# A change to a kernel

A Trainium2 kernel in raw Bass. Each change is traced through the code before it is run; then its result is given, and at the end why.

## The inputs

From the reference program:

~~~python
D_MODEL = 1024
BATCH = 1
SEQ = 256
DEPTH = 2
N_CONV_LAYERS = DEPTH // 2
N_ATTN_LAYERS = DEPTH - N_CONV_LAYERS
CONV_WIDTH = 3
HEAD_DIM = 64
N_HEADS = D_MODEL // HEAD_DIM
BRANCHES = ((128, 1), (512, 4), (2048, 16))
N_BRANCHES = len(BRANCHES)
Q_WIDTH = N_BRANCHES * N_HEADS * HEAD_DIM
D_FF = -(-8 * D_MODEL // (3 * 256)) * 256
ROPE_THETA = 10000.0
RMS_EPS = 1e-6
NEG_INF = -1e30
DEPTH_2 = 1
ATTN_HEADS = 8
HEAD_DIM_2 = D_MODEL // 16
ATTN_WIDTH = ATTN_HEADS * HEAD_DIM_2
ROPE_DIM = HEAD_DIM_2 // 4
ROPE_THETA_2 = 500000.0
MOBA_BLOCK = 256
MOBA_TOP_K = 3
QUERY_CHUNK = 64
POOL_WINDOWS = (2, 4, 8, 16)
POOL_GROUPS = len(POOL_WINDOWS)
POOL_WIDTH = D_MODEL // 2
POOL_GROUP_DIM = POOL_WIDTH // POOL_GROUPS
N_BRANCHES_2 = 2
IN_WIDTH = 3 * ATTN_WIDTH + POOL_WIDTH + N_BRANCHES_2 * D_MODEL
D_FF_2 = 2816
EPS = 1e-6
NEG_INF_2 = -1e30
_drawn_inputs = setup_inputs
def setup_inputs(seed=0):
    out = dict(first_inputs(seed))
    for name, value in second_inputs(seed + 1).items():
        if name != "x":
            out[name + "_2"] = value
    return out
def setup_inputs(seed=0):
    import zlib
    import numpy as np
    out = dict(_drawn_inputs(seed))
    spreads = {}
    factors = {'norm_mix_g_2': 8.0,
     'b_gate_2': 6.418,
     'q_norm_g_2': 8.0,
     'k_norm_g_2': 8.0,
     'pool_scale_2': 2.897,
     'norm_ffn_g_2': 7.173,
     'conv_b_2': 7.83}
    for name, (base, spread) in spreads.items():
        noise = np.random.default_rng([zlib.crc32(name.encode()), seed]).standard_normal(out[name].shape)
        drawn = base * np.exp(spread * noise) if base else spread * noise
        out[name] = __import__('jax').numpy.asarray(drawn.astype(out[name].dtype))
    for name, factor in factors.items():
        out[name] = (out[name] * factor).astype(out[name].dtype)
    return out
~~~

## The kernel

This version passes the check below. Parts that the changes do not touch are left out, as marked.

~~~python
from contextlib import ExitStack
import numpy as np
import concourse.bass as bass
from concourse import mybir
F32 = mybir.dt.float32
F32R = mybir.dt.float32r
BF16 = mybir.dt.bfloat16
I32 = mybir.dt.int32
ALU = mybir.AluOpType
ACT = mybir.ActivationFunctionType
AX = mybir.AxisListType
ds = bass.ds
P = 128
D = 1024
T = 256
KD = D // P
DFF = 2816
KF = DFF // P
HD = 64
# ... lines 20 to 23 left out
QSCALE = HD ** -0.5
BRANCHES = ((128, 1), (512, 4), (2048, 16))
# ... lines 26 to 37 left out
    def __init__(self, name, count, kt, cols, pieces, loops=0, empty_last=False, banked=True):
        self.name, self.count, self.cols, self.pieces = name, count, cols, pieces
        self.kts = kt if isinstance(kt, tuple) else (kt,) * 4
        self.kt = self.kts[0]
# ... lines 42 to 51 left out
    def n(self, j, i):
        return i * 4 + (self.n0 + j)
    def n2(self, j, i):
        return i * 8 + 2 * (self.n0 + j)
def build(nc, a, out):
# ... lines 57 to 59 left out
    with ctx:
# ... lines 61 to 118 left out
        m_hi = at("m_hi", [P, KD, T], F32R, e)
        kT = at("kT", [P, 3, T], F32, e + 8192)
        qT = at("qT", [P, 3, T], F32, e + 11264)
        v_tok = at("v_tok", [P, 2, 3 * P], F32, e + 14336)
        rope_a = at("rope_a", [P, 2, 3 * P], F32, e + 17408)
        m_lo = at("m_lo", [P, KD, T], F32R, e + 22528)
        prob = at("prob", [P, 2304], F32, e + 30720)
# ... lines 126 to 149 left out
        ps = ctx.enter_context(nc.psum_tensor("ps", [P, 8, 512], F32))
        flat = ps[:].rearrange("p b c -> p (b c)")
# ... lines 152 to 201 left out
        for ph in phases:
# ... lines 203 to 216 left out
        product_done = sem("product_done")
# ... lines 218 to 244 left out
        tile_a_done = sem("tile_a_done")
        bank_scored = sem("bank_scored")
        roped = sem("roped")
        qk_turned = sem("qk_turned")
        qk_stored = sem("qk_stored")
# ... lines 250 to 257 left out
        head_done = sem("head_done")
        o_stored = sem("o_stored")
        o_hi, o_split = sem("o_hi"), sem("o_split")
# ... lines 261 to 266 left out
        def slot(t, s, ph, j=0):
# ... lines 268 to 270 left out
        class Chain:
# ... lines 272 to 277 left out
            def enter(self, i, per, first=0):
                self.i, self.per, self.start = i, per, self.count
                self.count -= first * per
                self.first = first
            def leave(self, times):
                got = self.count + self.first * self.per - self.start
                assert got == self.per, (got, self.per)
                self.count = self.start + self.per * times
                self.i = None
# ... lines 287 to 303 left out
        after = {"conv_out": 1, "down0": 2, "w_o": 3, "down1": 4, "w_out2": 5, "down2": 6}
# ... lines 305 to 333 left out
        rcol = small[:, 50:52]
# ... lines 335 to 340 left out
        def run(eng, ph, body, chain=None, per=0, peel=0):
# ... lines 342 to 356 left out
        def wait_emptied(eng, ph, j, i, back=0):
# ... lines 358 to 381 left out
        def ahead(ph, j, i, split, by):
            if isinstance(i, int):
                n = ph.n0 + 4 * i + j + by
                if n < TOTAL and chunk_at[n] is not None:
                    p2, l2 = chunk_at[n]
                    split(p2, l2 % 4, l2 // 4)
            else:
                split(ph, (j + by) % 4, i + (j + by) // 4)
        N_CONST = 16 * (sum(len(g) for g in VECS[1:]) + 3)
        TILE_BANK, TILE_BANK_0 = (0, 1, 2, 0, 1, 2), (0, 1, 2, 3, 4, 5)
        S_AT = ((3 * 512, 5 * 512), (4 * 512, 6 * 512 + 256))
        S_ORDER = ((0, 0, 0), (1, 1, 0), (0, 0, 1), (0, 0, 2), (1, 0, 0), (0, 1, 0), (1, 0, 1), (1, 0, 2), (0, 1, 1),
                   (1, 1, 1), (0, 1, 2), (1, 1, 2))
        PT_AT = ((384, 0), (1152, 1920))
        TURNS = 4 * 8
        HEADS, PAIRS = 16, 8
        PAIR_S, PAIR_O = (4, 6), 5
        SOFT2 = ((2, 4, 6, 10), (32, 34, 36, 38))
        def load_vectors(eng, g, signal):
# ... lines 401 to 412 left out
        def _(sp):
# ... lines 414 to 449 left out
            for ph in phases:
                if ph.name in ("down0", "down1"):
                    load_post(after[ph.name])
                if ph.name == "up1":
# ... lines 454 to 457 left out
                    for w, src in enumerate(("q_norm_g_2", "k_norm_g_2")):
                        sp.dma_start(g_qk[:, w, :], a[src].broadcast_to([P, HD])).then_inc(hybrid_in, 16)
# ... lines 460 to 478 left out
        def _(pe):
            def ready(ph, j, i, bank=True):
                pe.wait_ge(lo_ready, ph.n2(j, i) + 2)
                n = ph.n0 + j + (4 * i if isinstance(i, int) else 0)
                if bank and (used[n] > 0 or not isinstance(i, int)):
                    pe.wait_ge(emptied[n % 4], used[n] if isinstance(i, int) else i + used[n])
            def feature_major(ph, j, hi, lo, bank=None, kt=None, k0=0, signal=True, tile=None, middle=None):
# ... lines 486 to 488 left out
                kt = ph.kt if kt is None else kt
# ... lines 490 to 502 left out
            def feature_major_first(ph, j, hi, lo, bi):
# ... lines 504 to 506 left out
                for part in range(2):
                    k0, k1 = ph.part(j, part)
                    pe.wait_ge(hi_ready, ph.n2(j, 0) + part + 1)
                    for k in range(k0, k1):
                        pe.wait_ge(norm_hi, norm_count(bi, 0, 0, k))
                        for m, (c, o) in enumerate(outs):
                            nc.tensor.matmul(o, wh[:, k, c], hi[:, k, :], start=(k == 0 and m == 0), stop=False,
                                             skip_group_check=True)
# ... lines 515 to 519 left out
                    for k in range(k0, k1):
                        for c, o in outs:
                            ins = nc.tensor.matmul(o, wl[:, k, c], hi[:, k, :], start=False, stop=(k == KD - 1),
                                                   skip_group_check=True)
# ... lines 524 to 550 left out
            def tokens_high(ph, j, t, ks, bank, hi, bi, k0=0):
# ... lines 552 to 554 left out
                for k in ks:
                    pe.wait_ge(norm_hi, norm_count(bi, t, 0, k0 + k))
                    nc.tensor.matmul(o, hi[:, k0 + k, tok(t)], wh[:, k, :], start=(k0 + k == 0), stop=False,
                                     skip_group_check=True)
                    nc.tensor.matmul(o, hi[:, k0 + k, tok(t)], wl[:, k, :], start=False, stop=False,
                                     skip_group_check=True)
            def tokens_hi_weights(ph, j, t, ks, bank, hi, lo, bi, r, k0=0, between=None):
                wh, o = slot(w_hi, (ph.n0 + j) % 4, ph, j % 4), ps[:, bank, 0:ph.cols]
                pe.wait_ge(hi_ready, ph.n2(j, 0) + 2)
                for k in ks:
                    pe.wait_ge(norm_hi, norm_count(bi, t, r, k0 + k))
                    nc.tensor.matmul(o, hi[:, k0 + k, tok(t)], wh[:, k, :], start=(k0 + k == 0), stop=False,
                                     skip_group_check=True)
                if between:
                    between()
                for k in ks:
                    pe.wait_ge(norm_split, norm_count(bi, t, r, k0 + k))
                    nc.tensor.matmul(o, lo[:, k0 + k, tok(t)], wh[:, k, :], start=False, stop=False,
                                     skip_group_check=True)
            def tokens_lo_weights(ph, j, t, ks, bank, hi, k0=0):
                wl, o = slot(w_lo, (ph.n0 + j) % 4, ph, j % 4), ps[:, bank, 0:ph.cols]
                pe.wait_ge(lo_ready, ph.n2(j, 0) + 2)
                for k in ks:
                    ins = nc.tensor.matmul(o, hi[:, k0 + k, tok(t)], wl[:, k, :], start=False, stop=(k == ks[-1]),
                                           skip_group_check=True)
                return ins
            def tokens_low(ph, j, t, ks, bank, lo, bi, k0=0):
# ... lines 582 to 584 left out
                for k in ks:
                    pe.wait_ge(norm_split, norm_count(bi, t, 0, k0 + k))
                    ins = nc.tensor.matmul(o, lo[:, k0 + k, tok(t)], wh[:, k, :], start=False, stop=(k0 + k == KD - 1),
                                           skip_group_check=True)
# ... lines 589 to 649 left out
            def turn_probs(src, at_, n):
                for kt in range(2):
                    for g in range(n):
                        for qt in range(kt, 2):
                            s0 = g * P if qt == 0 else n * P + g * 256 + kt * P
                            d0 = at_ + (g * 256 + qt * P if kt == 0 else n * 256 + g * P)
                            ins = nc.tensor.transpose(flat[:, d0:d0 + P], src[:, s0:s0 + P], ident[:])
                ins.then_inc(prob_turned, 1)
            def attn_step(i, project, attend):
                ph, q = by_name["qkv"], i - 1
                first = isinstance(i, int) and i == 0
                tail = isinstance(i, int) and i == 8
                banks = TILE_BANK_0 if first else TILE_BANK
# ... lines 663 to 670 stand in the diff
                        o0 = S_AT[hh][qt] + g * w
                        if (hh, qt, g) == (0, 1, 2):
                            pe.wait_ge(bank_scored, q + 1)
                        ins = nc.tensor.matmul(flat[:, o0:o0 + w], qT[f, g, tok(qt)], kT[f, g, 0:w], start=True, stop=True,
                                               skip_group_check=True)
                        if (hh, qt, g) == (1, 1, 0):
                            ins.then_inc(bank_scored, 1)
                        if (qt, g) == (1, 2):
                            ins.then_inc(scored, 1)
                def turn_p():
                    pe.wait_ge(max_set, q * 2 + 2)
                    for hh in range(2):
                        pe.wait_ge(prob_set, q * 2 + (hh + 1))
                        for g in range(3):
                            for kt, qt in ((0, 0), (0, 1), (1, 1)):
                                s0 = hh * 1152 + (g * P if qt == 0 else 384 + g * T + kt * P)
# ... lines 687 to 695 stand in the diff
                                f = slice(hh * HD, (hh + 1) * HD)
                                c = PT_AT[hh][kt] + (g * T + qt * P if kt == 0 else g * P)
                                ins = nc.tensor.matmul(ps[f, 3 + qt, 384:512], v_tok[:, kt, g * P + hh * HD:g * P + (hh + 1) * HD],
                                                       prob[:, c:c + P], start=(g == 0 and kt == 0),
                                                       stop=(g == 2 and kt == qt), skip_group_check=True)
                    ins.then_inc(head_done, 1)
                def turn(n):
                    pe.wait_ge(roped, i * 4 + (n + 1))
                    for g in range(3):
                        ins = nc.tensor.transpose(ps[:, banks[n], g * P:(g + 1) * P], rope_a[:, n % 2, g * P:(g + 1) * P],
                                                  ident[:])
                    ins.then_inc(qk_turned, 1)
                def out_tiles(j, t, ks, first=False, last=False):
                    return tokens(by_name["w_o"], j, t, ks, Y_BANK[3][t][j % 2], m_hi, m_lo, k0=j // 2 * 4, first=first,
                                  last=last)
                if first:
                    ready(ph, 0, i, bank=False)
                    tokens_high(ph, 0, 0, range(KD), banks[0], m_hi, 2)
                    turn_x(2, 1, 0)
                    tokens_low(ph, 0, 0, range(4), banks[0], m_lo, 2)
                    turn_x(2, 1, 1)
                    tokens_low(ph, 0, 0, range(4, KD), banks[0], m_lo, 2).then_inc(tile_a_done, 1)
                    tokens_hi_weights(ph, 1, 0, range(KD), banks[2], x_hi, x_lo, 2, 1)
                    tokens_lo_weights(ph, 1, 0, range(KD), banks[2], x_hi).then_inc(tile_a_done, 1)
                    tokens_high(ph, 0, 1, range(KD), banks[1], m_hi, 2)
                    tokens_low(ph, 0, 1, range(KD), banks[1], m_lo, 2).then_inc(product_done, 1)
                    token_major(ph, 1, 1, banks[3], x_hi, x_lo, signal=1, tile=tile_in(2, 1, 1))
                    ready(ph, 2, i, bank=False)
                    token_major(ph, 2, 0, banks[4], x_hi, x_lo, signal=1, done=tile_a_done)
                    turn(0)
                    turn(1)
                    token_major(ph, 2, 1, banks[5], x_hi, x_lo, signal=2)
# ... lines 728 to 733 stand in the diff
                    pe.wait_ge(v_stored, 8)
                    pe.wait_ge(lo_ready, w.n2(0, 0) + 2)
                    out_tiles(0, 0, range(4), first=True)
                    out_tiles(0, 1, range(4), first=True).then_inc(product_done, 1)
                    pe.wait_ge(lo_ready, w.n2(2, 0) + 1)
# ... lines 739 to 750 stand in the diff
                    ready(ph, 1, i, bank=False)
                    pe.wait_ge(v_stored, i)
                    token_major(ph, 1, 0, banks[2], x_hi, x_lo, signal=1, done=tile_a_done)
                    turn_p()
# ... lines 755 to 761 stand in the diff
                    token_major(ph, 2, 0, banks[4], x_hi, x_lo, signal=1, done=tile_a_done)
                    turn(3)
                    pe.wait_ge(qk_stored, i * 4 + 3)
                    token_major(ph, 2, 1, banks[5], x_hi, x_lo, signal=2)
# ... lines 766 to 773 left out
            def pair_scores(r):
                if r > 0:
                    pe.wait_ge(prob_stored, PAIRS + 2 * r)
                for qt in range(2):
                    c, w = tok(qt), P * (qt + 1)
# ... lines 779 to 788 left out
            def pair_values(r):
                pe.wait_ge(prob_stored, PAIRS + 2 * r + 2)
                if r > 0:
                    pe.wait_ge(o_split, 8 + r)
                for kt in range(2):
                    for hh in range(2):
# ... lines 795 to 798 left out
                        if kt == 1:
                            ins.then_inc(head_done, 1)
# ... lines 801 to 805 left out
            def emit(ph):
# ... lines 807 to 882 left out
                elif name in ("conv_out", "w_out2"):
# ... lines 884 to 887 left out
                    if name == "conv_out":
# ... lines 889 to 894 left out
                        tokens(ph, 2, 0, range(4), bank[0][0], hi, lo, k0=4, last=True, tile=tile).then_inc(y_done, 1)
                        ready(ph, 3, 0, bank=False)
                        tokens(ph, 3, 0, range(4), bank[0][1], hi, lo, k0=4, last=True).then_inc(y_done, 1)
                        tokens(ph, 2, 1, range(4), bank[1][0], hi, lo, k0=4, last=True).then_inc(product_done, 1)
# ... lines 899 to 901 left out
                        tokens(ph, 3, 1, range(1, 4), bank[1][1], hi, lo, k0=4, last=True).then_inc(product_done, 1)
                    else:
# ... lines 904 to 916 left out
                        tokens(ph, 3, 0, range(4), bank[0][1], hi, lo, k0=4, last=True).then_inc(y_done, 1)
# ... lines 918 to 920 left out
                        tokens(ph, 3, 1, range(4), bank[1][1], hi, lo, k0=4, last=True).then_inc(product_done, 1)
                elif name in ("down0", "down1", "down2"):
                    bi, bank = after[name], Y_BANK[after[name]]
                    tile = tiles_of(unit0["up" + name[-1]], 2)
                    for l in range(6):
                        half, j = l // 4, l % 4
                        ready(ph, j, half, bank=False)
                        for t in range(2):
                            ins = tokens(ph, l, t, range(DOWN_KT[j]), bank[t][half], a_hi, a_lo, k0=DOWN_K0[j],
                                         first=(j == 0), last=(j == 3), tile=tile if half == 0 and t == 0 else None)
# ... lines 931 to 936 left out
                    for l in (6, 7):
                        ready(ph, l % 4, 1, bank=False)
                        ins = tokens(ph, l, 0, range(5), bank[0][1], a_hi, a_lo, k0=DOWN_K0[l % 4], last=(l == 7))
# ... lines 940 to 944 left out
                    if name != "down2":
                        turn_x(bi, 0, 1)
                    tokens(ph, 7, 1, range(5), bank[1][1], a_hi, a_lo, k0=DOWN_K0[3], last=True).then_inc(product_done, 1)
# ... lines 948 to 961 stand in the diff
                    pe.wait_ge(o_split, KD)
                    out_tiles(1, 1, range(4), first=True).then_inc(product_done, 1)
                    for j in (2, 3):
                        out_tiles(j, 0, range(3, 4), last=True).then_inc(y_done, 1)
                    out_tiles(2, 1, range(4), last=True).then_inc(product_done, 1)
# ... lines 967 to 969 left out
                    out_tiles(3, 1, range(1, 4), last=True).then_inc(product_done, 1)
                elif name == "qkv2a":
# ... lines 972 to 984 left out
                    tokens(ph, 1, 1, range(KD), 4 + b1, x_hi, x_lo, first=True, last=True).then_inc(product_done, 1)
# ... lines 986 to 1016 left out
                elif name == "branches":
# ... lines 1018 to 1020 left out
                    pe.wait_ge(o_split, 8 + 4)
# ... lines 1022 to 1028 left out
        def _(act):
            def split(ph, j, i, parts=(0, 1)):
                n, s = ph.n(j, i), (ph.n0 + j) % 4
                for part in parts:
                    r, src = raw_slot(ph, j, part)
                    act.wait_ge(raw_in[r], raw_level(ph, j, i, part))
                    if part == 0 and (not isinstance(i, int) or n >= 4):
                        act.wait_ge(product_done, n - 3)
                    a, b = ph.part(j, part)
                    nc.scalar.activation(w_hi[:, s, a * ph.cols:b * ph.cols], src, ACT.Copy)\
                        .then_inc(hi_ready, 3 if part and ph.empty_last and j == 2 else 1)
            def high(bi, t, r, k):
                name, c = bounds[bi][1][r]
                dst = m_hi if bi == 2 and r == 0 else x_hi
                nc.scalar.activation(dst[:, k, tok(t)], ps[:, TURN_BANK[bi][t][k // 4], k % 4 * P:(k % 4 + 1) * P],
                                     ACT.Identity, scale=v(name, c + k)).then_inc(norm_hi, 1)
            def high_pair(bi, k, bank):
                name, c = bounds[bi][1][0]
                nc.scalar.activation(x_hi[:, k, :], ps[:, bank, k % 2 * T:(k % 2 + 1) * T], ACT.Identity,
                                     scale=v(name, c + k)).then_inc(norm_hi, 1)
# ... lines 1049 to 1054 left out
            def root_y(bi, t):
                act.wait_ge(y_squared, y_count(bi, t, 1))
                act.wait_ge(bias_set, 2 * (bi - 1) + t + 1)
                nc.scalar.activation(small[:, 70 + t:71 + t], small[:, 66 + t:67 + t], ACT.Sqrt,
                                     bias=small[:, 68 + t:69 + t], scale=1.0 / D).then_inc(y_rooted, 1)
# ... lines 1060 to 1064 left out
            def root_h(bi, t):
                act.wait_ge(h_squared, 2 * bi + t + 1)
                nc.scalar.activation(small[:, 48 + t:49 + t], small[:, 74 + t:75 + t], ACT.Sqrt, bias=small[:, 0:1],
                                     scale=1.0 / D).then_inc(h_rooted, 1)
# ... lines 1069 to 1130 left out
            def hidden_high(ph, u, p, i):
                act.wait_ge(act_turned, u + (pair0[ph.name] + 1))
                nc.scalar.activation(a_hi[:, ds(i * 4 + 2 * p, 2), :], ps[:, 4 + p, :].rearrange("p (m t) -> p m t", m=2),
                                     ACT.Copy).then_inc(mid_hi, 1)
# ... lines 1135 to 1154 left out
            def last_high(ph, u):
                act.wait_ge(mid_ready, 4 + u + 1)
                nc.scalar.activation(a_hi[:, ds(u * 2, 2), :], mid[:, 0], ACT.Copy).then_inc(mid_hi, 1)
            def up_conv_body(ph):
                def body(j, i):
# ... lines 1160 to 1164 left out
                    for m in range(2):
                        f = i * 4 + (j // 2 * 2 + j % 2 * KF + m)
                        ins = nc.scalar.activation(gate[:, j % 2, m, :], scaled[:, j % 2, m, :], ACT.Identity,
                                                   bias=vec[:, ds(f + col["conv_b_2"], 1)],
                                                   scale=vec[:, ds(f + col["conv_w_2_2"], 1)])
# ... lines 1170 to 1177 left out
            def softmax_exp(src, spans, c, at_):
                act.wait_ge(max_set, c + 1)
                for t, cols in enumerate(spans):
                    nc.scalar.activation(src[:, cols], src[:, cols], ACT.Exp, bias=small[:, at_[1] + t:at_[1] + t + 1],
                                         scale=QSCALE, accum_out=small[:, at_[2] + t:at_[2] + t + 1]).then_inc(exped, 1)
            def attn_step(i, project, attend, last=False):
                ph, q = by_name["qkv"], i - 1
                tail, w_o_ = not project, by_name["w_o"]
                banks = TILE_BANK if attend else TILE_BANK_0
                def exps():
                    for hh in range(2):
                        c = hh * 1152
                        softmax_exp(prob[:, c:c + 1152], (slice(0, 384), slice(384, 1152)), q * 2 + hh, SOFT2[hh])
                def turned():
                    act.wait_ge(prob_turned, q + 1)
                    nc.scalar.activation(prob[:, 0:384], flat[:, S_AT[0][0]:S_AT[0][0] + 384], ACT.Copy)
                    nc.scalar.activation(prob[:, 384:1920], flat[:, S_AT[0][1]:S_AT[0][1] + 1536], ACT.Copy)
                    nc.scalar.activation(prob[:, 1920:2304], flat[:, S_AT[1][0]:S_AT[1][0] + 384], ACT.Copy)\
                        .then_inc(prob_stored, 1)
                def store(n):
                    act.wait_ge(qk_turned, i * 4 + (n + 1))
                    dst = qT if n < 2 else kT
                    nc.scalar.activation(dst[:, :, tok(n % 2)],
                                         ps[:, banks[n], 0:384].rearrange("p (g c) -> p g c", g=3), ACT.Copy)\
                        .then_inc(qk_stored, 1)
                def split_next(j):
                    if last:
                        split(*next_chunk(ph, ph.count + j))
                    else:
# ... lines 1207 to 1212 stand in the diff
                    warm(3)
                    turned()
                    act.wait_ge(head_done, PAIRS)
                    nc.scalar.activation(m_hi[:, 7, :].rearrange("p (t c) -> p t c", t=2), ps[:, 3:5, 384:512], ACT.Copy)\
                        .then_inc(o_hi, 1)
                elif not attend:
                    split_next(0)
                    split_next(1)
                    for n in range(4):
# ... lines 1222 to 1227 stand in the diff
                    if last:
                        act.wait_ge(product_done, ph.n(0, i) + 1)
                        act.wait_ge(o_stored, 6)
                        nc.scalar.activation(flat2(m_hi[:, 0:6, :]), flat2(y[:, 0:6, :]), ACT.Copy).then_inc(o_hi, 6)
# ... lines 1232 to 1245 stand in the diff
                    act.wait_ge(product_done, qk_chunk(k) + 1)
                    if k > 0:
                        act.wait_ge(qk_summed, k)
                    if k == 0:
                        act.wait_ge(col_set, 2 * 4 + 2)
                    for t in range(2):
                        ins = nc.scalar.activation(acc[:, t, :], ps[:, bk + 4 * t, 0:256], ACT.Square,
                                                   scale=rcol[:, t:t + 1])
                    ins.then_inc(qk_squared, 1)
                elif what == "root":
                    act.wait_ge(qk_summed, k + 1)
                    nc.scalar.activation(small[:, 16:24], small[:, 8:16], ACT.Sqrt, bias=small[:, 0:1],
                                         scale=1.0 / HD).then_inc(qk_rooted, 1)
# ... lines 1259 to 1269 left out
                elif what == "turned":
                    for hh in range(2):
                        act.wait_ge(prob_turned, PAIRS + 2 * k + hh + 1)
                        nc.scalar.activation(probT2[:, hh], ps[:, PAIR_S[hh], 0:384], ACT.Copy).then_inc(prob_stored, 1)
                else:
                    act.wait_ge(head_done, PAIRS + 2 * k + 2)
                    nc.scalar.activation(t_hi[:, k, :], ps[:, PAIR_O, 0:T], ACT.Copy).then_inc(o_hi, 1)
# ... lines 1277 to 1280 left out
            def emit(ph):
# ... lines 1282 to 1312 left out
                elif name in ("down0", "down1"):
# ... lines 1314 to 1320 left out
                    square_y(after[name], 0, 0)
                    square_y(after[name], 1, 0)
                    for l in range(5, 8):
# ... lines 1324 to 1330 stand in the diff
                elif name == "qkv2a":
                    for r in range(2):
                        hybrid_part("square", r)
# ... lines 1334 to 1344 left out
                elif name == "qkv2b":
                    for r in (2, 3):
# ... lines 1347 to 1350 left out
                        if r == 3:
                            act.wait_ge(pooled, 1)
                            nc.scalar.activation(t_hi[:], u_pad[:, :, 16:], ACT.Copy).then_inc(pool_hi, 1)
# ... lines 1354 to 1382 left out
                elif name == "branches":
# ... lines 1384 to 1386 left out
                    for j in range(4):
# ... lines 1388 to 1391 left out
                        nc.scalar.activation(mix_hi[:, 2 * j:2 * j + 2, :], mid[:, j % 2], ACT.Copy).then_inc(mid_hi, 1)
# ... lines 1393 to 1415 left out
        def _(dve):
            link = Chain(dve, v_seq)
            def split(ph, j, i, parts=(0, 1)):
                s = (ph.n0 + j) % 4
                two = ph.empty_last and j == 2
                for part in parts:
                    r, src = raw_slot(ph, j, part)
                    dve.wait_ge(hi_ready, ph.n2(j, i) + (part + 1))
                    a, b = ph.part(j, part)
                    c = slice(a * ph.cols, b * ph.cols)
                    nc.vector.tensor_tensor(w_lo[:, s, c], src, w_hi[:, s, c], ALU.subtract)\
                        .then_inc(lo_ready, 3 if part and two else 1)
            def low(bi, t, r, k):
                name, c = bounds[bi][1][r]
                hi, lo = (m_hi, m_lo) if bi == 2 and r == 0 else (x_hi, x_lo)
                nc.vector.scalar_tensor_tensor(
                    out=lo[:, k, tok(t)], in0=ps[:, TURN_BANK[bi][t][k // 4], k % 4 * P:(k % 4 + 1) * P],
                    scalar=v(name, c + k), in1=hi[:, k, tok(t)], op0=ALU.mult, op1=ALU.subtract).then_inc(norm_split, 1)
            def low_pair(bi, k, bank):
                name, c = bounds[bi][1][0]
                dve.wait_ge(norm_hi, norm_count(bi, 0, 0, k // 2 * 2 + 1))
                nc.vector.scalar_tensor_tensor(
                    out=x_lo[:, k, :], in0=ps[:, bank, k % 2 * T:(k % 2 + 1) * T], scalar=v(name, c + k),
                    in1=x_hi[:, k, :], op0=ALU.mult, op1=ALU.subtract).then_inc(norm_split, 1)
# ... lines 1440 to 1455 left out
            def invert(bi, t):
                dve.wait_ge(h_rooted, 2 * bi + t + 1)
                nc.vector.reciprocal(rcol[:, t:t + 1], small[:, 48 + t:49 + t]).then_inc(col_set, 1)
# ... lines 1459 to 1535 left out
            def hidden_low(ph, u, p, i):
                dve.wait_ge(mid_hi, u + (unit0[ph.name] + 1))
                k = ds(i * 4 + 2 * p, 2)
                nc.vector.tensor_tensor(a_lo[:, k, :], ps[:, 4 + p, :].rearrange("p (m t) -> p m t", m=2), a_hi[:, k, :],
                                        ALU.subtract).then_inc(mid_split, 1)
# ... lines 1541 to 1601 left out
            def rope(i, n, banks):
                ph, t = by_name["qkv"], n % 2
                if t == 0:
                    dve.wait_ge(tile_a_done, i * 3 + (n // 2 + 1))
                else:
                    dve.wait_ge(product_done, ph.n(n // 2, i) + 1)
                if not (isinstance(i, int) and i == 0 and n == 0):
                    dve.wait_ge(roped, i * 4 + n)
                if not (isinstance(i, int) and i == 0 and n < 2):
                    dve.wait_ge(qk_turned, i * 4 + (n - 1))
                x_ = ps[:, banks[n], 0:384].rearrange("p (g c) -> p g c", c=HD)
                o = rope_a[:, t].rearrange("p (g c) -> p g c", c=HD)
                w = rope_b[:].rearrange("p (g c) -> p g c", c=HD)
                half = HD // 2
                def table(tab, c0, n_):
                    return tab[:, t, c0:c0 + n_].unsqueeze(1).to_broadcast([P, 6, n_])
                nc.vector.tensor_tensor(o, x_, table(cos, 0, HD), ALU.mult)
                nc.vector.tensor_tensor(w[:, :, 0:half], x_[:, :, half:HD], table(sin, 0, half), ALU.mult)
                link(nc.vector.tensor_tensor(w[:, :, half:HD], x_[:, :, 0:half], table(sin, half, half), ALU.mult))
                nc.vector.tensor_tensor(rope_a[:, t], rope_a[:, t], rope_b[:], ALU.add).then_inc(roped, 1)
            def attn_step(i, project, attend, last=False):
                ph, q, w_o_ = by_name["qkv"], i - 1, by_name["w_o"]
                banks = TILE_BANK if attend else TILE_BANK_0
                def max_of(hh):
                    c = hh * 1152
                    masked_max(prob[:, c:c + 1152], mask3, ((slice(0, 384), S_AT[hh][0]), (slice(384, 1152), S_AT[hh][1])),
                               q * 2 + hh, SOFT2[hh])
                def scale(hh):
                    c = hh * 1152
                    normalise(prob[:, c:c + 1152], (slice(0, 384), slice(384, 1152)), q * 2 + hh, SOFT2[hh])
                def split_next(j):
                    if last:
                        split(*next_chunk(ph, ph.count + j))
                    else:
# ... lines 1636 to 1650 stand in the diff
                    split(w_o_, 3, 0)
                    dve.wait_ge(o_hi, KD)
                    nc.vector.tensor_tensor(m_lo[:, 7, :].rearrange("p (t c) -> p t c", t=2), ps[:, 3:5, 384:512],
                                            m_hi[:, 7, :].rearrange("p (t c) -> p t c", t=2), ALU.subtract)\
                        .then_inc(o_split, 1)
                elif not attend:
                    rope(i, 0, banks)
                    split(ph, 2, i)
# ... lines 1659 to 1685 stand in the diff
                                        ALU.subtract).then_inc(o_split, k1 - k0)
            def hybrid_qkv(r):
                bk = qk_chunk(r) % 4
                dve.wait_ge(qk_squared, r + 1)
                nc.vector.tensor_reduce(small[:, 8:16], acc[:].rearrange("p t (g c) -> p (t g) c", c=HD), AX.X, ALU.add)\
                    .then_inc(qk_summed, 1)
                dve.wait_ge(qk_rooted, r + 1)
                link(nc.vector.reciprocal(small[:, 24:32], small[:, 16:24]))
                if r > 0:
                    dve.wait_ge(qk_turned, TURNS + r)
                q4 = qk[:].rearrange("p t (g c) -> p t g c", c=HD)
                inv = small[:, 24:32].rearrange("p (t g) -> p t g", t=2)
                link(nc.vector.tensor_tensor(inv, inv, rcol.unsqueeze(2).to_broadcast([P, 2, 4]), ALU.mult))
                inv = inv.unsqueeze(3).to_broadcast([P, 2, 4, HD])
                for t in range(2):
                    ins = nc.vector.tensor_scalar(v2[:, t, r, :], ps[:, bk + 4 * t, 256:384], rcol[:, t:t + 1], None,
# ... lines 1702 to 1743 left out
            def head_out(r):
                dve.wait_ge(o_hi, 8 + r + 1)
                nc.vector.tensor_tensor(t_lo[:, r, :], ps[:, PAIR_O, 0:T], t_hi[:, r, :], ALU.subtract).then_inc(o_split, 1)
            def emit(ph):
# ... lines 1748 to 1791 left out
                elif name == "up2":
                    run(dve, ph, up_conv_body(ph), link, 4, peel=1)
# ... lines 1794 to 1798 left out
                elif name in ("down0", "down1"):
# ... lines 1800 to 1804 left out
                        ahead(ph, l % 4, l // 4, split, 2)
                    gain_y(bi, 0, 0)
                    gain_y(bi, 1, 0)
                    for l in (5, 6):
# ... lines 1809 to 1818 stand in the diff
                    dve.wait_ge(hybrid_in, 5 * 16)
                    ahead(ph, 0, 0, split, 2)
                    hybrid_qkv(0)
                    ahead(ph, 1, 0, split, 2)
# ... lines 1823 to 1922 left out
        def _(pool):
# ... lines 1924 to 1950 left out
            for ph, bi in order():
                if ph is not None:
# ... lines 1953 to 1963 left out
                    elif name == "branches":
                        for j in range(4):
                            pool.wait_ge(mid_hi, unit0[name] + j + 1)
                            nc.gpsimd.tensor_tensor(mix_lo[j // 2][:, j % 2 * 2:j % 2 * 2 + 2, :], mid[:, j % 2],
                                                    mix_hi[:, 2 * j:2 * j + 2, :], ALU.subtract).then_inc(mid_split, 1)
# ... lines 1969 to 1978 left out
def constants():
# ... lines 1980 to 1983 left out
    parts = [additive((k <= q) & (q - k <= w) & ((q - k) % d == 0)) for w, d in BRANCHES]
# ... lines 1985 to 2010 left out
    for name, value in given.items():
# ... lines 2012 to 2018 left out
~~~

## The check

Each version is built for the chip and then run in the instruction-level simulator with its race detector on. The run must end, and the outputs must be finite and agree with the reference within bounds. A version can fail by a data race, a semaphore race, a deadlock, NaN or inf, wrong values, a read of memory that it has not written, or a refusal by the build. The simulator fills memory that was never written with NaN and refuses most reads of bytes that still belong to an earlier tile.

## Change 1, to the kernel above

~~~diff
--- before.py
+++ after.py
@@ -663,8 +663,6 @@
                 def score():
                     if isinstance(i, int) and i == 1:
                         pe.wait_ge(v_stored, 1)
-                    else:
-                        pe.wait_ge(o_stored, q)
                     pe.wait_ge(qk_stored, q * 4 + 4)
                     for hh, qt, g in S_ORDER:
                         w, f = P * (qt + 1), slice(hh * HD, (hh + 1) * HD)
@@ -687,9 +685,11 @@
                                 d0 = S_AT[hh][1] + g * T + qt * P if kt == 0 else S_AT[hh][0] + g * P
                                 ins = nc.tensor.transpose(flat[:, d0:d0 + P], prob[:, s0:s0 + P], ident[:])
                     ins.then_inc(prob_turned, 1)
-                def value():
+                def value(q):
                     pe.wait_ge(prob_stored, q + 1)
                     pe.wait_ge(v_stored, q + 1)
+                    if not (isinstance(q, int) and q in (0, 7)):
+                        pe.wait_ge(o_stored, q)
                     for g in range(3):
                         for kt, qt in ((0, 0), (0, 1), (1, 1)):
                             for hh in range(2):
@@ -728,6 +728,7 @@
                     turn(2)
                     turn(3)
                 elif tail:
+                    value(q - 1)
                     score()
                     w = by_name["w_o"]
                     pe.wait_ge(o_split, 6)
@@ -739,12 +740,14 @@
                     out_tiles(2, 0, range(2))
                     turn_p()
                     out_tiles(1, 0, range(4), first=True)
-                    value()
+                    pe.wait_ge(o_split, 7)
+                    value(q)
                 else:
+                    if not (isinstance(i, int) and i == 1):
+                        value(q - 1)
+                    score()
                     ready(ph, 0, i, bank=False)
-                    pe.wait_ge(qk_stored, i * 4)
                     token_major(ph, 0, 0, banks[0], m_hi, m_lo, signal=1, done=tile_a_done)
-                    score()
                     pe.wait_ge(va_stored, i)
                     token_major(ph, 0, 1, banks[1], m_hi, m_lo, signal=1)
                     turn(0)
@@ -755,7 +758,6 @@
                     turn(1)
                     pe.wait_ge(qk_stored, i * 4 + 1)
                     token_major(ph, 1, 1, banks[3], x_hi, x_lo, signal=1)
-                    value()
                     turn(2)
                     ready(ph, 2, i, bank=False)
                     pe.wait_ge(qk_stored, i * 4 + 2)
@@ -948,14 +950,14 @@
                 elif name == "qkv":
                     attn_step(0, True, False)
                     attn_step(1, True, True)
-                    with pe.Fori(2, 8) as i:
+                    attn_step(2, True, True)
+                    with pe.Fori(3, 8) as i:
                         attn_step(i, True, True)
                     attn_step(8, False, True)
                 elif name == "w_o":
                     def out_tiles(j, t, ks, first=False, last=False):
                         return tokens(ph, j, t, ks, Y_BANK[3][t][j % 2], m_hi, m_lo, k0=j // 2 * 4, first=first, last=last)
                     ready(ph, 2, 0, bank=False)
-                    pe.wait_ge(o_split, 7)
                     out_tiles(2, 0, range(2, 3))
                     ready(ph, 3, 0, bank=False)
                     out_tiles(3, 0, range(3))
@@ -1207,6 +1209,9 @@
                         split(ph, j, i + 1)
                 if tail:
                     split(w_o_, 2, 0)
+                    act.wait_ge(head_done, 7)
+                    nc.scalar.activation(m_hi[:, 6, :].rearrange("p (t c) -> p t c", t=2), ps[:, 3:5, 384:512], ACT.Copy)\
+                        .then_inc(o_hi, 1)
                     exps()
                     act.wait_ge(lo_ready, 2 * w_o_.n0)
                     split(w_o_, 3, 0)
@@ -1222,6 +1227,10 @@
                         store(n)
                 else:
                     split(ph, 2, i)
+                    if not (isinstance(i, int) and i == 1):
+                        act.wait_ge(head_done, q)
+                        nc.scalar.activation(y[:, ds(q - 1, 1), :].rearrange("p o (t c) -> p (o t) c", t=2),
+                                             ps[:, 3:5, 384:512], ACT.Copy).then_inc(o_stored, 1)
                     exps()
                     store(0)
                     split_next(0)
@@ -1232,14 +1241,8 @@
                     turned()
                     store(1)
                     split_next(1)
-                    act.wait_ge(head_done, q + 1)
-                    nc.scalar.activation(y[:, ds(q, 1), :].rearrange("p o (t c) -> p (o t) c", t=2), ps[:, 3:5, 384:512],
-                                         ACT.Copy).then_inc(o_stored, 1)
                     store(2)
                     store(3)
-                    if last:
-                        act.wait_ge(o_stored, 7)
-                        nc.scalar.activation(m_hi[:, 6, :], y[:, 6, :], ACT.Copy).then_inc(o_hi, 1)
             def hybrid_part(what, k):
                 if what == "square":
                     bk = qk_chunk(k) % 4
@@ -1324,7 +1327,8 @@
                         ahead(ph, l % 4, 1, split, 2)
                 elif name == "qkv":
                     attn_step(0, True, False)
-                    with act.Fori(1, 7) as i:
+                    attn_step(1, True, True)
+                    with act.Fori(2, 7) as i:
                         attn_step(i, True, True)
                     attn_step(7, True, True, last=True)
                     attn_step(8, False, True)
@@ -1636,15 +1640,24 @@
                         split(ph, j, i + 1)
                 def store_v(t):
                     if t == 0:
-                        dve.wait_ge(tile_a_done, i * 3 + 3)
+                        dve.wait_ge(tile_a_done, q * 3 + 3)
+                        if not (isinstance(i, int) and i == 1):
+                            dve.wait_ge(head_done, q)
                     else:
-                        dve.wait_ge(product_done, ph.n(3, i) + 1)
-                    nc.vector.tensor_scalar(v_tok[:, t, :], ps[:, banks[4 + t], 0:384], rcol[:, t:t + 1], None, ALU.mult)\
+                        dve.wait_ge(product_done, ph.n(3, q) + 1)
+                    v_bank = (TILE_BANK_0 if isinstance(i, int) and i == 1 else TILE_BANK)[4 + t]
+                    nc.vector.tensor_scalar(v_tok[:, t, :], ps[:, v_bank, 0:384], rcol[:, t:t + 1], None, ALU.mult)\
                         .then_inc(v_stored if t else va_stored, 1)
                 if not project:
                     split(w_o_, 2, 0, parts=(0,))
+                    store_v(0)
+                    store_v(1)
                     max_of(0)
                     max_of(1)
+                    dve.wait_ge(o_hi, 7)
+                    nc.vector.tensor_tensor(m_lo[:, 6, :].rearrange("p (t c) -> p t c", t=2), ps[:, 3:5, 384:512],
+                                            m_hi[:, 6, :].rearrange("p (t c) -> p t c", t=2), ALU.subtract)\
+                        .then_inc(o_split, 1)
                     scale(0)
                     scale(1)
                     split(w_o_, 2, 0, parts=(1,))
@@ -1659,27 +1672,24 @@
                     for n in range(1, 4):
                         rope(i, n, banks)
                     split_next(0)
+                    split_next(1)
+                else:
                     store_v(0)
                     store_v(1)
-                    split_next(1)
-                else:
-                    split(ph, 2, i)
-                    rope(i, 0, banks)
                     max_of(0)
                     max_of(1)
+                    split(ph, 2, i, parts=(0,))
+                    rope(i, 0, banks)
                     scale(0)
+                    scale(1)
                     rope(i, 1, banks)
-                    scale(1)
+                    split(ph, 2, i, parts=(1,))
                     split_next(0)
                     rope(i, 2, banks)
                     if last:
                         output_low(0, 6)
                     rope(i, 3, banks)
                     split_next(1)
-                    store_v(0)
-                    if last:
-                        output_low(6, 7)
-                    store_v(1)
             def output_low(k0, k1):
                 dve.wait_ge(o_hi, k1)
                 nc.vector.tensor_tensor(flat2(m_lo[:, k0:k1, :]), flat2(y[:, k0:k1, :]), flat2(m_hi[:, k0:k1, :]),
@@ -1809,10 +1819,11 @@
                         ahead(ph, l % 4, 1, split, 2)
                 elif name == "qkv":
                     attn_step(0, True, False)
-                    with dve.Fori(1, 7) as i:
-                        link.enter(i, 8, first=1)
+                    attn_step(1, True, True)
+                    with dve.Fori(2, 7) as i:
+                        link.enter(i, 8, first=2)
                         attn_step(i, True, True)
-                        link.leave(6)
+                        link.leave(5)
                     attn_step(7, True, True, last=True)
                     attn_step(8, False, True)
                 elif name == "qkv2a":
~~~

### Trace

1. Hunks in order.
- PE `score()`: loses `pe.wait_ge(o_stored, q)` for every step except i = 1. It writes banks 3 to 7 at `S_AT`.
- PE `value(q)`: takes an argument and gains an `o_stored` wait unless q is 0 or 7. It writes `ps[f, 3 + qt, 384:512]`, banks 3 and 4.
- PE tail: `value(q - 1)` before `score()`, and an `o_split` 7 wait before the last `value(q)`.
- PE main: `value(q - 1)`, `score()`, then projection. The `qk_stored` i*4 wait and the old `value()` go.
- PE loop: step 2 is peeled, `Fori(3, 8)`. In `w_o` the `o_split` 7 wait goes.
- ACT: the copy of `ps[:, 3:5, 384:512]` moves to the next step, before `exps()`. The tail copies head 6 straight to `m_hi`. Step 1 is peeled.
- DVE: `store_v` moves one step later, with a `head_done` wait. The tail forms `m_lo[:, 6]` from banks 3 and 4. Splits are reordered. Step 1 is peeled and the Chain gets `first=2`.

2. Does the start-up block? At i = 1, q = 0, PE waits `v_stored` 1 and `qk_stored` 4. DVE `store_v(0)` waits `tile_a_done` 3; step 0 of PE raises that three times. `store_v(1)` waits `product_done` for chunk 3 of trip 0, raised by `token_major(ph, 2, 1, banks[5], x_hi, x_lo, signal=2)`. `v_stored` then reaches 1. The V banks come from `TILE_BANK_0`, 4 and 5, matching step 0. PE is released.

3. A middle trip, i = 4, q = 3. PE `value(2)` waits `prob_stored` 3 (ACT `turned()` of step 3), `v_stored` 3 (DVE step 3) and `o_stored` 2 (the ACT copies of steps 2 and 3). All precede it. `head_done` becomes 3. DVE `store_v(0)` waits `head_done` 3 before overwriting `v_tok`, and ACT waits `head_done` 3 before its copy. PE later waits `va_stored` 4 and `v_stored` 4, which DVE step 4 gives. There is no cycle.

4. The last trips. At i = 7 ACT makes `o_stored` 6, then `act.wait_ge(o_stored, 6)` and `o_hi` 6. DVE `output_low(0, 6)` makes `o_split` 6. At i = 8 `value(6)` waits `o_stored` 6, `head_done` reaches 7, ACT raises `o_hi` to 7, and DVE raises `o_split` to 7. `pe.wait_ge(o_split, 7)` is then met, so `value(7)` runs; it raises `head_done` to 8 = PAIRS. No wait lacks its increment.

5. Can `prob` be overwritten while `value(q - 1)` reads it? The writer is `max_of`, through `masked_max`, whose body is left out. `value` precedes `score()` on PE, and the Trainium skill's TensorE page states that MATMULs complete in program order. A wait on `scored` inside `masked_max` would therefore cover it; that line is not printed.

6. What did the removed `o_stored` wait protect? One job was that the new O must not overwrite an uncopied O. That moved into `value`: `value(2)` waits `o_stored` 2. The other job concerns banks, because `score()` and O share banks 3 and 4. `S_AT[0][0]` is 1536, bank 3 columns 0 to 383; `S_AT[1][0]` is 2048, bank 4 columns 0 to 383. O lies in columns 384 to 511 of the same two banks, on all 128 partitions.

7. Run PE and ACT at i = 2, q = 1, the first trip with a delayed value. PE: `value(0)` ends with `ins.then_inc(head_done, 1)`, giving 1. PE then enters `score()`. Since i is not 1, its only wait before the first matmul is `pe.wait_ge(qk_stored, q * 4 + 4)`, which is 8, from ACT `store(3)` of step 1. `S_ORDER` starts with (0, 0, 0): 128 columns at flat 1536, bank 3. (0, 0, 1) and (0, 0, 2) follow in bank 3, and (1, 0, 0) in bank 4.
ACT: after `store(3)` of step 1 it does `split(ph, 2, 2)`, then `act.wait_ge(head_done, q)` with value 1, then reads `ps[:, 3:5, 384:512]`. The `o_stored` increment comes after that read.

8. Is there another edge from the ACT copy to the score matmuls? `qk_stored` 8 is raised before the copy in ACT order, so it says nothing about the copy. `bank_scored` is PE's own. The `o_stored` wait inside `value(0)` is skipped, and for later q it covers only earlier copies. `bank_scored` guards only (0, 1, 2). Nothing orders the two: `head_done` releases the ACT read just when PE may go on to write bank 3.

9. Do disjoint columns save it? The Trainium skill's PSUM page says that a TensorE write and a ScalarE read in one bank and 32-partition quadrant at the same time collide, even at disjoint columns, with wrong data for the reader. Both accesses cover all quadrants: a score output fills 128 query partitions. The code elsewhere avoids this: `low_pair` waits for both halves of a bank (`k // 2 * 2 + 1`). So this is a real bank conflict.

10. Remaining places. If ACT is late, its copy can also meet the DVE `max_of(0)` reads of bank 3, since printed lines show no `o_stored` or `head_done` wait between them beyond the one in `store_v`. The tail repeats the hazard: `value(6)`, then `score()`, with ACT reading banks 3 and 4 after `head_done` 7. The DVE read for `m_lo[:, 6]` precedes `scale`, whose `prob_set` gates `turn_p`, and `o_split` 7 gates `value(7)`; these close.

11. Chain: `Fori(2, 7)` has 5 trips. `enter` subtracts 2*8, while step 1 outside the loop has added 8, so the level at trip 2 continues; `leave(5)` matches. Operands: the copy through `ds(q - 1, 1)` has the form of the old one, and ScalarE may read PSUM.

12. Forecast: deadlock, counts and stale data close on the printed lines. The unordered pair is the ACT read of banks 3 and 4 against the PE score writes, first at i = 2 and again in each later step including the tail. The two are released together, so overlap is to be expected. A data race by PSUM bank conflict is forecast.

Verdict before the run: it fails with a data race (chance of passing: 10 in 100).

### Result

The version failed with a data race.

~~~text
PsumBankConflict: PSUM bank conflict (core 0): Activation READ(ps) and the earlier PE WRITE(ps) both use PSUM bank 3, partitions 0-31, and nothing orders them: the earlier instruction is PE instruction #1926 and engine Activation is only synchronized with PE instructions through #1922.
Prior Instruction I-2964 :  PE Matmult out=[dt.float32@ps_set+1792:[[4096, 128], [1, 128]]] in=[dt.float32@kT_91_set+512:[[768, 64], [1, 128]], dt.float32@qT_92_set+512:[[768, 64], [1, 128]]] start_tensor_calc=True stop_tensor_calc=True tile_size=(64, 128) tile_position=(0, 0) 
Current Instruction I-7187 : ACT Activation out=[dt.float32@y_56_set:R[Activation_tmp_7185][[2048, 128], [1, 256]]] in=[dt.float32@ps_set+1920:[[4096, 128], [512, 2], [1, 128]], 0, 1, 0] func=ActivationFunctionType.Copy  update:S[o_stored]++1
~~~

## Trying a fix

Steps 7 and 8 found this. `ps_set+1792` is bank 3, column 256: score (0, 0, 2), PE #1926. `ps_set+1920` is O at column 384, read by the ACT copy raising `o_stored`; its sync, #1922, precedes the scores. Step 10 names the tail, where `o_hi` signals the read.

~~~diff
--- before.py
+++ after.py
@@ -664,4 +664,8 @@
                     if isinstance(i, int) and i == 1:
                         pe.wait_ge(v_stored, 1)
+                    elif tail:
+                        pe.wait_ge(o_hi, 7)
+                    else:
+                        pe.wait_ge(o_stored, q)
                     pe.wait_ge(qk_stored, q * 4 + 4)
                     for hh, qt, g in S_ORDER:
~~~

At steps 2 to 7 the ACT copy raises `o_stored` to q, so the scores follow the read; in the tail `o_hi` 7 does this, as `o_stored` ends at 6. `max_of` is then ordered too, through the scores. The new risk is a deadlock: ACT splits chunk 2 before its copy, while DVE splits it only after `max_of`. The raw slots likely need only earlier chunks freed. A hidden race elsewhere remains possible. Chance of passing: 80 in 100.

The patched version passed the check.

The run confirms that the counts close without deadlock and that the pair is ordered; no chip ran the patched version. The patch cures the fault and keeps the delayed `value`. It gives up overlap of the ACT copy with `score()`, scores outside banks 3 and 4 included. "`max_of` is then ordered too" and the raw-slot remark rest on left-out lines. No other place needs mending; the `o_stored` wait in `value` is now redundant.

## Why change 1 failed

The rule is the message's and that of the Trainium skill's PSUM page: two engines in one bank and quadrant must be ordered, even at disjoint columns. By that page an overlap on a chip raises an error and mostly gives the reader wrong data, so a run on a chip can go wrong as well. Before the change, `pe.wait_ge(o_stored, q)` at the head of `score()` protected the ACT read.

The trace in hindsight. The forecast was right, and by the true cause: steps 6 to 8 find the shared banks and the missing edge from the ACT copy to the scores, and step 9 supplies the bank rule. Step 5, on `prob`, rests on the unprinted body of `masked_max`, and step 11 partly on unprinted lines of `Chain`. Step 12 therefore claims too much where it says that stale data closes on the printed lines. The first run stopped at this pair and settled neither doubt; the pass of the patched version shows no fault at either. The second fault in step 10, the ACT copy against the `max_of(0)` read of bank 3, never showed by itself. In the patched version the scores follow the copy, so a wait on `scored` in `masked_max`, likely there, closes it. The tail repeat is closed by the wait for `o_hi` 7.

To carry over. When a wait is moved from one consumer to another in a software-pipelining change, list every PSUM bank that each access after the old wait touches, reads included. Check that each is still ordered against the other engine's accesses, by bank and quadrant rather than by column.
